# A change to a kernel

A Trainium2 kernel in Tile for eight cores. Each change is traced through the code before it is run; then its result is given, and at the end why.

## The inputs

From the reference program:

~~~python
D_MODEL = 2048
BATCH = 1
SEQ = 256
DEPTH = 2
CHUNK = 64
Q_BLOCK = 128
SB_HEADS = 6
SB_HEAD_DIM = 128
SB_WIDTH = SB_HEADS * SB_HEAD_DIM
SSM_WIDTH = D_MODEL // 4
SSM_GROUP = 16
SSM_GROUPS = SSM_WIDTH // SSM_GROUP
SSM_STATE = 64
DSA_HEADS = 6
DSA_HEAD_DIM = 128
DSA_WIDTH = DSA_HEADS * DSA_HEAD_DIM
IDX_HEADS = 16
IDX_DIM = 64
DSA_MAX_TOPK = 256
REL_BUCKETS = 32
REL_MAX_DIST = 128
D_MIX = SB_WIDTH + SSM_WIDTH + DSA_WIDTH
D_FF = 5504
CONV_WIDTH = 3
N_MOD = 6
LN_EPS = 1e-5
DEEPNORM_ALPHA = (2 * DEPTH) ** 0.25
DEEPNORM_BETA = (8 * DEPTH) ** -0.25
IN_SIZES = (SB_WIDTH, SB_WIDTH, SB_WIDTH, SSM_WIDTH, DSA_WIDTH, DSA_WIDTH, DSA_WIDTH,
            IDX_HEADS * IDX_DIM, IDX_DIM, IDX_HEADS)
IN_COLS = sum(IN_SIZES)
IN_SPLIT_POINTS = tuple(int(s) for s in np.cumsum(IN_SIZES)[:-1])
kernel_name = "hybrid_sb_s5_dsa_deepnorm_adaln_trunk"
~~~

## The kernel

This version passes the check below. Parts that the changes do not touch are left out, as marked.

~~~python
import math
from itertools import islice
import ml_dtypes
import numpy as np
import concourse.bass as bass
from concourse import mybir
BF = mybir.dt.bfloat16
F32 = mybir.dt.float32
AF = mybir.ActivationFunctionType
OP = mybir.AluOpType
AX = mybir.AxisListType
SYNC = mybir.DependencyInfo(mybir.DependencyClass.Sync, mybir.DependencyReason.DATA)
P = 128
T = 256
D = 2048
KT = 16
NFF = 688
NEG = -1e30
ALPHA = 4.0 ** 0.25
SC = 128 ** -0.5
EPS = 1e-5
MAGIC = 12582912.0
CORE = ("core_a", "core_b", "hbm")
GROUPS = [list(range(8))]
Q_OFF = dict(sbq=0, sbk=768, sbv=1536, ssm=2304, dq=2816, dk=3584, dv=4352, iq=5120, ik=6144, iw=6208)
# ... lines 26 to 39 left out
def _bucket(rel):
    n = abs(rel)
    b = n if n < 8 else 8 + sum(n >= x for x in (12, 16, 23, 32, 46, 64, 91))
    return b + (16 if rel > 0 else 0)
def _consts():
# ... lines 45 to 56 left out
    tau = np.tile(np.arange(T, dtype=np.float32)[None], (P, 1))
# ... lines 58 to 69 left out
    own = np.zeros((8, P, P), np.float32)
    pc = np.zeros((8, P, 513), np.float32)
# ... lines 72 to 80 left out
def kernel(tc, ins, outs):
    nc = tc.nc
    pe, dve, act, pool, sp = nc.tensor, nc.vector, nc.scalar, nc.gpsimd, nc.sync
    pid = nc.partition_id()
# ... lines 85 to 87 left out
    own_d = nc.inline_tensor(own_np, "cst_own")
    pc_d = nc.inline_tensor(pc_np, "cst_pc")
    def within(v, hi):
        return nc.s_assert_within(v, 0, hi, skip_runtime_bounds_check_because="the core index is in range(8)")
    head = within(pid - (pid >= 6) - (pid >= 7) * (pid - 6), 5)
    isx = pid >= 6
    bias_scr = nc.dram_tensor("bias_scr", [P, 511], BF)
    def coll(out, in_, stream, **pat):
        with tc.collective(replica_groups=GROUPS, shared_outs=[out], sems=1, stream=stream) as cc:
            inc = cc.remote_dma_broadcast_einops(out, in_, remote_sem=cc.sems[0], **pat)
            cc.wait_inc(cc.sems[0], inc, acquire=[out])
    with (
        tc.sbuf_pool(name="cst", bufs=1) as cst,
        tc.sbuf_pool(name="wts", bufs=1) as wp,
        tc.sbuf_pool(name="work", bufs=1) as wk,
        tc.psum_pool(name="ps", bufs=1) as psp,
        nc.allow_non_contiguous_dma(reason="small parameter loads"),
    ):
        def psum(shape=(P, 512), dtype=F32, tag="mm", name="psmm"):
            return psp.tile(list(shape), dtype, tag=tag, bufs=4 if tag == "mm" else 2, name=name)
        def ptr(shape, dtype=BF):
            return psp.tile(list(shape), dtype, tag="tr", bufs=2, name="pstr")
        def tt(o, a, b, op, eng=dve):
            eng.tensor_tensor(o, a, b, op)
        c16 = cst.tile([16, 128], BF, name="c16")
        sp.dma_start(out=c16[:], in_=ins["c"][0].rearrange("(k p) -> k p", p=128))
        rbc = cst.tile([32, 1], BF, name="rbc")
        pool.dma_start(out=rbc[:], in_=ins["rel_bias"][:, bass.ds(head, 1)])
        pc = cst.tile([P, 513], F32, name="pc")
        own = cst.tile([P, P], BF, name="own")
        cb = cst.tile([P, 1280], BF, name="cb")
        act.dma_start(out=cb[:], in_=cb_d[:, :])
        barow = cst.tile([12, 256], BF, name="barow")
        act.dma_start(out=barow[:], in_=ins["b_ada"][:, :].rearrange("l (m f) -> (l m) f", m=6)[:, bass.ds(pid * 256, 256)])
        ident, negu, negones = cb[:, 0:128], cb[:, 128:256], cb[:, 256:384]
        sbneg, onehot = cb[:, 384:768], cb[0:32, 768:1279]
        NB = 12
        chain = []
        def wdma(out, in_):
            i = sp.dma_start(out=out, in_=in_)
            if len(chain) >= 4:
                tc.add_manual_dep(i.ins, chain[-4].ins.name, SYNC, reason="bounded weight prefetch")
            chain.append(i)
        def cols(dst, src, off, n):
            parts = 4 if n >= 256 else 2
            kk = KT // parts
            for h in range(parts):
                wdma(dst[:, h * kk:(h + 1) * kk, :], src[h * kk * P:(h + 1) * kk * P, bass.ds(off, n)].rearrange("(k p) f -> p k f", p=P))
        def ld_ada(t, l, m):
            cols(t[:, :, 0:256], ins["w_ada"][l], pid * 256 + m * D, 256)
        def ld_win0(t, l):
            cols(t[:, :, 0:64], ins["w_in"][l], pid * 64 + Q_OFF["ssm"], 64)
            cols(t[:, :, 64:128], ins["w_in"][l], Q_OFF["ik"], 64)
        def ld_winq(t, l, half):
            for j, nm in enumerate((("dq", "dk"), ("sbq", "sbk"))[half]):
                base = Q_OFF[nm]
                off = pid * 128 + base + isx * (Q_OFF["iq"] + 128 * (2 * half + j) - base - 768) + (pid >= 7) * 384
                cols(t[:, :, 128 * j:128 * j + 128], ins["w_in"][l], within(off, 6208 - 128), 128)
        def ld_winv(t, l):
            cols(t[:, :, 0:128], ins["w_in"][l], head * 128 + Q_OFF["sbv"], 128)
            cols(t[:, :, 128:256], ins["w_in"][l], head * 128 + Q_OFF["dv"], 128)
            cols(t[:, :, 256:272], ins["w_in"][l], Q_OFF["iw"], 16)
        def ld_wout(t, l, i):
            f = t[:].rearrange("p k f -> p (k f)")
            if i == 0:
                wdma(out=f[:, 0:D], in_=ins["w_out"][l, bass.ds(head * 128, 128), :])
                wdma(out=f[:, D:2 * D], in_=ins["w_out"][l, bass.ds(head * 128 + 1280, 128), :])
            else:
                wdma(out=f[0:64, 0:D], in_=ins["w_out"][l, bass.ds(pid * 64 + 768, 64), :])
        def ld_wup(t, l, i):
            src = ins["w_up"][l]
            if i < 4:
                cols(t[:, :, 0:256], src, pid * NFF + (i // 2) * 256 + (i % 2) * 5504, 256)
            elif i == 4:
                cols(t[:, :, 0:128], src, pid * NFF + 512, 128)
                cols(t[:, :, 128:256], src, pid * NFF + 512 + 5504, 128)
            else:
                cols(t[:, :, 0:48], src, pid * NFF + 640, 48)
                cols(t[:, :, 48:112], src, pid * NFF + 6128, 64)
        def ld_wdn(t, l, i):
            f = t[:].rearrange("p k f -> p (k f)")
            src = ins["w_down"][l]
            for j in range(2):
                k = 2 * i + j
                n = P if k < 5 else 48
                wdma(out=f[0:n, j * D:(j + 1) * D], in_=src[k * P:k * P + n, :])
        stream = []
        for l in range(2):
            if l == 0:
                stream += [(("ada", 0, m), ld_ada, (0, m)) for m in (0, 1)]
            stream += [(("win", l, 0), ld_win0, (l,)), (("win", l, 1), ld_winq, (l, 0)), (("win", l, 2), ld_winq, (l, 1)), (("win", l, 3), ld_winv, (l,))]
            stream += [(("ada", l, m), ld_ada, (l, m)) for m in (2, 3, 4, 5)]
            stream += [(("wout", l, i), ld_wout, (l, i)) for i in range(2)]
            if l == 0:
                stream += [(("ada", 1, m), ld_ada, (1, m)) for m in (0, 1)]
            stream += [(("wup", l, i), ld_wup, (l, i)) for i in range(6)]
            stream += [(("wdn", l, i), ld_wdn, (l, i)) for i in range(3)]
        W = {}
        pos = dict(next=0, done=0)
        def fill(limit=99):
            while pos["next"] < min(len(stream), pos["done"] + NB, limit):
                key, fn, args = stream[pos["next"]]
                W[key] = wp.tile([P, KT, 272], BF, tag="w", bufs=NB, name="w_" + "_".join(map(str, key)))
                fn(W[key], *args)
                pos["next"] += 1
        def done(*key):
            assert stream[pos["done"]][0] == key, (stream[pos["done"]][0], key)
            pos["done"] += 1
            fill()
        fill(2)
        xin = [wk.tile([P, D], BF, tag=f"recv{m}", name=f"xin{m}") for m in range(2)]
# ... lines 199 to 201 left out
        cf = cst.tile([P, 572], F32, name="cf")
# ... lines 203 to 205 left out
        a_re = cst.tile([P, 4], BF, name="a_re")
        a_im = cst.tile([P, 4], BF, name="a_im")
        ldt = cst.tile([P, 4], BF, name="ldt")
        pool.dma_start(out=a_re[:], in_=ins["ssm_a_re"].rearrange("l (i g) p -> (g p) (l i)", i=2))
        pool.dma_start(out=a_im[:], in_=ins["ssm_a_im"].rearrange("l (i g) p -> (g p) (l i)", i=2))
        for g in range(2):
            src = ins["ssm_log_dt"]
            pool.dma_start(
                out=ldt[64 * g:64 * g + 64, :],
                in_=src[:, :].rearrange("l (i g) -> g (l i)", g=2)[g:g + 1, :].to_broadcast([64, 4]),
            )
        b_re = cst.tile([P, 4, 16], BF, name="b_re")
        b_im = cst.tile([P, 4, 16], BF, name="b_im")
        pool.dma_start(out=b_re[:], in_=ins["ssm_b_re"].rearrange("l (i g) p h -> (g p) (l i) h", i=2))
        pool.dma_start(out=b_im[:], in_=ins["ssm_b_im"].rearrange("l (i g) p h -> (g p) (l i) h", i=2))
        c_re = cst.tile([64, 2, 64], BF, name="c_re")
        c_im = cst.tile([64, 2, 64], BF, name="c_im")
        pool.dma_start(out=c_re[:], in_=ins["ssm_c_re"].rearrange("l g h p -> (g h) l p"))
        pool.dma_start(out=c_im[:], in_=ins["ssm_c_im"].rearrange("l g h p -> (g h) l p"))
        eps_t = cst.tile([P, 1], F32, name="eps_t")
        dve.memset(eps_t[:], EPS)
        mhalf = cst.tile([P, 1], F32, name="mhalf")
# ... lines 228 to 230 left out
        cond = cst.tile([P, KT], BF, name="cond")
        csg = cst.tile([P, KT], F32, name="csg")
        act.activation(csg[:], condp[:], AF.Tanh, scale=0.5)
        dve.scalar_tensor_tensor(csg[:], csg[:], 1.0, condp[:], OP.add, OP.mult)
        dve.tensor_scalar(cond[:], csg[:], 0.5, None, OP.mult)
        bap = ptr([P, 2, 12])
        for j in range(2):
            pe.transpose(bap[:, j, :], barow[:, j * P:(j + 1) * P], ident[0:12, 0:12])
        ba = cst.tile([P, 2, 12], F32, name="ba")
        dve.tensor_copy(ba[:], bap[:])
        modn = {l: cst.tile([P, 6, KT], F32, name=f"modn{l}") for l in range(2)}
        def ada(l, ms, stream):
            n = len(ms)
            ps = ptr([P, n * 2], F32)
            for i, m in enumerate(ms):
                w = W["ada", l, m]
                for j in range(2):
                    for k in range(KT):
                        pe.matmul(ps[:, 2 * i + j:2 * i + j + 1], lhsT=w[:, k, j * P:(j + 1) * P], rhs=cond[:, k:k + 1],
                                  start=(k == 0), stop=(k == KT - 1))
                done("ada", l, m)
            loc = cst.tile([P, n, 2], F32, name=f"mloc{l}{ms[0]}")
            dve.tensor_tensor(
                loc[:], ps[:].rearrange("p (m j) -> p m j", j=2),
                ba[:, :, l * 6 + ms[0]:l * 6 + ms[0] + n].rearrange("p j m -> p m j"), OP.add)
            allm = cst.tile([P, 8, n * 2], F32, name=f"mall{l}{ms[0]}")
            coll(allm[:], loc[:].rearrange("p m j -> p (m j)"), stream, repeat="R p f -> S p R f")
            for i, m in enumerate(ms):
                last = dve.tensor_scalar(
                    modn[l][:, m, :].rearrange("p (r j) -> p r j", j=2), allm[:, :, 2 * i:2 * i + 2],
                    0.0 if m in (0, 3) else 1.0, None, OP.add)
            return last
        gate0 = ada(0, [0, 1], "ada")
        u0 = [wk.tile([P, KT, P], BF, tag=f"ug{m}", name=f"u0{m}") for m in range(2)]
        xT = [wk.tile([P, KT, P], BF, tag=f"part{m}", name=f"xT{m}") for m in range(2)]
        for m in range(2):
            for k in range(0, KT, 4):
                tp = ptr([P, 4, P])
                for j in range(4):
# ... lines 270 to 274 left out
        for m in range(2):
            for k in range(KT):
                if k % 4 == 3:
                    act.activation(u0[m][:, k, :], xT[m][:, k, :], AF.Identity, scale=modn[0][:, 1, k:k + 1], bias=modn[0][:, 0, k:k + 1])
                else:
                    dve.tensor_scalar(u0[m][:, k, :], xT[m][:, k, :], modn[0][:, 1, k:k + 1], modn[0][:, 0, k:k + 1], OP.mult, OP.add)
        def late(eng, out, in_):
            i = eng.dma_start(out=out, in_=in_)
            tc.add_manual_dep(i.ins, gate0.ins.name, SYNC, reason="small loads behind the first exchange")
        dskb = cst.tile([64, 4], BF, name="dskb")
        late(pool, dskb[:, 0:2], ins["ssm_d"].rearrange("l g h -> (g h) l"))
        late(pool, dskb[:, 2:4], ins["b_glu"].rearrange("l f -> f l"))
        late(pool, pc[:], pc_d[bass.ds(pid, 1), :, :].rearrange("o p f -> (o p) f"))
        flag, adm = pc[:, 0:1], pc[0:16, 1:513].rearrange("p (m t) -> p m t", m=2)
        late(pool, own[:], own_d[bass.ds(pid, 1), :, :].rearrange("o p f -> (o p) f"))
        wglu = cst.tile([64, 2, 8, 64], BF, name="wglu")
        for l in range(2):
            late(pool, wglu[:, l], ins["w_glu"][l].rearrange("(r p) f -> p r f", p=64))
        lnrow = cst.tile([P, P], BF, name="lnrow")
        for t, nm in enumerate(("ln1_g", "ln1_b", "ln2_g", "ln2_b")):
            late(pool, lnrow[t * 32:(t + 1) * 32, :], ins[nm][:, :].rearrange("l (k p) -> (l k) p", p=P))
        cwT = []
        for l in range(2):
            cw = wk.tile([4, 11 * P], BF, tag=f"recv{l}", name=f"cw{l}")
            dve.memset(cw[:, 1328:1408], 0.0)
            for dst, off, n in ((0, 0, 640), (640, 5504, 640), (1280, 640, 48), (1344, 6144, 48)):
                late(pool, cw[0:3, dst:dst + n], ins["conv_w"][l][:, bass.ds(pid * NFF + off, n)])
                late(pool, cw[3:4, dst:dst + n], ins["conv_b"][l:l + 1, bass.ds(pid * NFF + off, n)])
            cwT.append(cw)
        def ct(name, shape=(P, 4)):
            return cst.tile(list(shape), F32, name=name)
        dt = ct("s_dt")
        act.activation(dt[:], ldt[:], AF.Exp)
        dtar, mag, th = ct("s_dtar"), ct("s_mag"), ct("s_th")
        tt(dtar[:], dt[:], a_re[:], OP.mult)
# ... lines 310 to 312 left out
        cosT = cst.tile([P, 4, T], BF, name="cosT")
        sinT = cst.tile([P, 4, T], BF, name="sinT")
        ab_re, ab_im = ct("s_abre"), ct("s_abim")
        TWO_PI = 6.2831845
        for li in range(4):
            ph = wk.tile([P, T], F32, tag=f"r{li % 2}", name="ph")
            dve.tensor_scalar(ph[:], tau, th[:, li:li + 1], None, OP.mult)
            for dst, one, shift in ((sinT, ab_im, 0.0), (cosT, ab_re, 0.25)):
                src = ph
                if shift:
                    src = wk.tile([P, T], F32, tag=f"sq{li % 2}", name="ph2")
                    dve.tensor_scalar(src[:], ph[:], shift, None, OP.add)
                rn = wk.tile([P, T], F32, tag=f"rl{li % 2}", name="rn")
                dve.tensor_scalar(rn[:], src[:], MAGIC, MAGIC, OP.add, OP.subtract)
                tt(rn[:], src[:], rn[:], OP.subtract)
                act.activation(dst[:, li, :], rn[:], AF.Sin, scale=TWO_PI)
                act.activation(one[:, li:li + 1], rn[:, 1:2], AF.Sin, scale=TWO_PI)
        tt(ab_re[:], ab_re[:], mag[:], OP.mult)
# ... lines 331 to 333 left out
        tt(tmp[:], a_im[:], a_im[:], OP.mult)
        tt(den[:], den[:], tmp[:], OP.add)
        dve.reciprocal(den[:], den[:])
        dve.tensor_scalar(nr[:], ab_re[:], -1.0, None, OP.add)
        tt(f_re[:], nr[:], a_re[:], OP.mult)
        tt(tmp[:], ab_im[:], a_im[:], OP.mult)
        tt(f_re[:], f_re[:], tmp[:], OP.add)
        tt(f_re[:], f_re[:], den[:], OP.mult)
        tt(f_im[:], ab_im[:], a_re[:], OP.mult)
# ... lines 343 to 345 left out
        bb = [cst.tile([P, 4, 16], F32, name=f"bb{r}") for r in range(2)]
        t16 = cst.tile([P, 4, 16], F32, name="t16")
# ... lines 348 to 353 left out
        tt(t16[:], b_re[:], fi_b, OP.mult)
        tt(bb[1][:], bb[1][:], t16[:], OP.add)
        bbT = cst.tile([64, 2, 2, 2, P], BF, name="bbT")
        cT = cst.tile([P, 2, 2, 3, 64], BF, name="cT")
        def ssm_setup(l):
            pb = ptr([64, 4, P])
            for r in range(2):
                bm = wk.tile([P, 2, 4, 16], BF, tag="bm", bufs=2, name="bm")
                for i in range(2):
                    tt(bm[:, i], bb[r][:, 2 * l + i, :].unsqueeze(1).to_broadcast([P, 4, 16]),
                       bmb[:, 4 * i:4 * i + 4].unsqueeze(2).to_broadcast([P, 4, 16]), OP.mult)
                    pe.transpose(pb[:, 2 * r + i, :], bm[:, i].rearrange("p g h -> p (g h)"), ident)
            dve.tensor_copy(bbT[:, l].rearrange("p r i f -> p (r i) f"), pb[:])
            pcx = ptr([P, 4, 64])
            for r, csrc in enumerate((c_re, c_im)):
                cm = wk.tile([64, 4, 64], BF, tag="cm", bufs=2, name="cm")
                tt(cm[:], csrc[:, l, :].unsqueeze(1).to_broadcast([64, 4, 64]),
                   bmc.unsqueeze(2).to_broadcast([64, 4, 64]), OP.mult)
                for i in range(2):
                    pe.transpose(pcx[:, 2 * r + i, :], cm[:, 2 * i:2 * i + 2, :].rearrange("p h f -> p (h f)"), ident[0:64, 0:64])
            dve.tensor_copy(cT[:, l, :, 0, :], pcx[:, 0:2, :])
            dve.tensor_scalar(cT[:, l, :, 1, :], pcx[:, 0:2, :], -1.0, None, OP.mult)
            dve.tensor_scalar(cT[:, l, :, 2, :], pcx[:, 2:4, :], -1.0, None, OP.mult)
        dsk = cst.tile([64, 4], F32, name="dsk")
        dve.tensor_copy(dsk[:, 0:2], dskb[:, 0:2])
        dve.tensor_scalar(dsk[:, 2:4], dskb[:, 2:4], 0.5, None, OP.mult)
        magt = []
        for l in range(2):
            mt = cst.tile([P, 2, P], F32, name=f"magt{l}")
            for i in range(2):
                pool.memset(mt[:, i, 0:1], 0.0)
                pool.tensor_scalar(mt[:, i, 1:P], tau[:, 1:P], 0.0, mag[:, 2 * l + i:2 * l + i + 1], OP.mult, OP.add)
            magt.append(mt)
        rbias = cst.tile([P, 2, T], BF, name="rbias")
        def bias_setup():
            rb32 = cst.tile([32, P], BF, name="rb32")
            dve.tensor_copy(rb32[:], rbc[:].to_broadcast([32, P]))
            bvp = psum()
            pe.matmul(bvp[:, 0:511], lhsT=rb32[:], rhs=onehot, start=True, stop=True)
            bv = wk.tile([P, 512], BF, tag="r0", name="bv")[:, 0:511]
            dve.tensor_copy(bv[:], bvp[:, 0:511])
            pool.dma_start(out=bias_scr[:, :], in_=bv[:])
            for qb in range(2):
                pool.dma_start(out=rbias[:, qb, :], in_=bass.AP(bias_scr, 255 - 128 * qb, [[510, P], [1, T]]))
        def conv_setup(l):
            pt = ptr([P, 11, 4])
            for i in range(11):
                pe.transpose(pt[:, i, :], cwT[l][:, i * P:(i + 1) * P], ident[0:4, 0:4])
            ctile = cst.tile([P, 11, 4], F32, name=f"cwT{l}")
            dve.tensor_copy(ctile[:], pt[:])
            dve.tensor_scalar(ctile[:, 5:10], ctile[:, 5:10], 0.5, None, OP.mult)
            dve.tensor_scalar(ctile[64:112, 10], ctile[64:112, 10], 0.5, None, OP.mult)
            cwT[l] = ctile
        lnT = cst.tile([P, 4, 2, KT], F32, name="lnT")
        def ln_setup():
            lnp = ptr([P, P])
            pe.transpose(lnp[:], lnrow[:], ident)
            dve.tensor_copy(lnT[:].rearrange("p t l k -> p (t l k)"), lnp[:])
        class U0:
            def __init__(self, t):
                self.t = t
            def natural(self, m):
                pass
            def rhs(self, k):
                return self.t[:, k, :]
            lhs = rhs
        class UG:
            def __init__(self, t):
                self.t = t
            def rhs(self, k):
                return self.t[:, :, (k % 2) * 8 + k // 2, :]
            def natural(self, m):
                self.n = wk.tile([P, KT, 8, 16], BF, tag=f"part{m}", name="unat")
                dve.tensor_copy(self.n[:].rearrange("p k r a -> p r k a"), self.t[:])
            def lhs(self, k):
                return self.n[:, (k % 2) * 8 + k // 2].rearrange("p r a -> p (r a)")
        def ln_rows(nm, l):
            t = cst.tile([P, T], BF, name=f"{nm}_{l}r")
            late(pool, t[:], bass.AP(ins[nm], l * D, [[T, 8], [0, 16], [1, T]]))
            return t
        xob = wk.tile([P, 2, T], BF, tag="az", name="xob")
        xv = ins["x"][0].rearrange("(m t) (q f) -> q m t f", m=2, q=8)
        for m in range(2):
            late(pool, xob[:, m, :], xv[:, m, bass.ds(pid * 16, 16), :])
        xa = []
        for m in range(2):
            t = wk.tile([P, T], F32, tag=f"xa{m}", bufs=2, name=f"xa{m}")
            dve.tensor_copy(t[:], xob[:, m, :])
            xa.append(t)
        def gate_rows(l, mod, name):
            g = wk.tile([P, 2, 8, 16], F32, tag="gexp", name="gexp")
            dve.tensor_copy(g[:], modn[l][:, mod, :].rearrange("p (q j) -> p j q", j=2).unsqueeze(3).to_broadcast([P, 2, 8, 16]))
            ps = psum([P, T])
            for j in range(2):
                pe.matmul(ps[:, j * P:(j + 1) * P], lhsT=g[:, j].rearrange("p q t -> p (q t)"), rhs=identf,
                          start=(j == 0), stop=(j == 1), skip_group_check=True)
            t = wk.tile([P, T], F32, tag=name, name=name)
            act.copy(t[:], ps[:])
            return t
        def mod_scale(l, sc_m, sh_m, gsl, bsl, name):
            s = wk.tile([P, KT], F32, tag="ms", bufs=2, name=f"s{name}")
            t = wk.tile([P, KT], F32, tag="mt", bufs=2, name=f"t{name}")
            sv = s[:].rearrange("p (j q) -> p j q", j=2)
            tv = t[:].rearrange("p (j q) -> p j q", j=2)
            nat = lambda ap: ap.rearrange("p (q j) -> p j q", j=2)
            sc, sh = nat(modn[l][:, sc_m, :]), nat(modn[l][:, sh_m, :])
            dve.tensor_tensor(sv, nat(gsl), sc, OP.mult)
            dve.tensor_tensor(tv, nat(bsl), sc, OP.mult)
            dve.tensor_tensor(tv, tv, sh, OP.add)
            return s, t
        mm = lambda o, a, b, st, sp_: pe.matmul(o, lhsT=a, rhs=b, start=st, stop=sp_, skip_group_check=True)
        W2 = lambda key, l, i, c0, n: W[key, l, i // 2][:].rearrange("p k f -> p (k f)")[:, (i % 2) * D + c0:(i % 2) * D + c0 + n]
        def proj(m, lhs_list, w, box):
            part = wk.tile([P, 8, T], BF, tag=f"part{m}", name=f"part{m}")
            n = len(lhs_list)
            pss = [psum() for _ in range(4)]
            for i, (lf, kk) in enumerate(lhs_list):
                if i < n - 2:
                    for q in range(4):
                        pe.matmul(pss[q][:], lhsT=lf, rhs=w(i, q * 512, 512)[0:kk, :], start=(i == 0), stop=False)
                    yield
            for q in range(4):
                for i in (n - 2, n - 1):
                    lf, kk = lhs_list[i]
                    pe.matmul(pss[q][:], lhsT=lf, rhs=w(i, q * 512, 512)[0:kk, :], start=(i == 0), stop=(i == n - 1))
                dst = part[:, 2 * q:2 * q + 2, :].rearrange("p b f -> p (b f)")
                if q % 2:
                    act.copy(dst, pss[q][:])
                else:
                    dve.tensor_copy(dst, pss[q][:])
            yield
            recv = wk.tile([P, 8, T], BF, tag=f"recv{m}", name=f"recv{m}")
            coll(recv[:], part[:], f"rs{m}", rearrange="R (S a) b c -> S (b a) R c")
            box["recv"] = recv
            yield
        def norm(m, box, gate, xa_m, s_t, t_t, grow, brow, last):
            recv = box["recv"]
            r = wk.tile([P, T], F32, tag=f"r{m}", name="r")
            st = wk.tile([P, 2], F32, tag="st", bufs=2, name="st")
            ps = psum([P, T])
            for R in range(8):
                pe.matmul(ps[:], lhsT=ident, rhs=recv[:, R, :], start=(R == 0), stop=(R == 7))
            dve.tensor_tensor(r[:], ps[:], gate[:], OP.mult)
            dve.scalar_tensor_tensor(r[:], xa_m[:], ALPHA, r[:], OP.mult, OP.add, accum_out=st[:, 0:1])
            sq = wk.tile([P, T], F32, tag=f"sq{m}", name="sq")
            act.activation(sq[:], r[:], AF.Square, accum_out=st[:, 1:2])
            yield
            pst = ptr([P, 2], F32)
            pe.matmul(pst[:], lhsT=bo, rhs=st[:], start=True, stop=True)
            sm = wk.tile([P, 4], F32, tag="sm", bufs=2, name="sm")
            dve.tensor_copy(sm[:, 0:2], pst[:])
            dve.scalar_tensor_tensor(sm[:, 2:3], sm[:, 0:1], sm[:, 0:1], sm[:, 1:2], OP.mult, OP.subtract)
            dve.tensor_scalar(sm[:, 3:4], sm[:, 2:3], -1.0, EPS, OP.mult, OP.add)
            pool.tensor_tensor(sm[:, 3:4], sm[:, 3:4], mhalf[:], OP.pow)
            if not last:
                nb = wk.tile([P, T], BF, tag=f"nb{m}", name="nb")
# ... lines 510 to 514 left out
                um = wk.tile([P, KT, 16], F32, tag=f"sq{m}", name="um")
                tt(um[:], tp[:].rearrange("p j (q t) -> p (j q) t", q=8), s_t[:].unsqueeze(2).to_broadcast([P, KT, 16]), OP.mult)
                ub = wk.tile([P, KT, 16], BF, tag=f"ub{m}", name="ub")
                tt(ub[:], um[:], t_t[:].unsqueeze(2).to_broadcast([P, KT, 16]), OP.add)
                ug = wk.tile([P, 8, KT, 16], BF, tag=f"ug{m}", name="ug")
                coll(ug[:].rearrange("p r k t -> p r (k t)"), ub[:].rearrange("p k t -> p (k t)"), f"ag{m}", repeat="R p f -> S p R f")
                box["u"] = UG(ug)
                yield
                nx = wk.tile([P, T], F32, tag=f"xa{m}", bufs=2, name="xa")
                dve.tensor_scalar(nx[:], r[:], sm[:, 0:1], sm[:, 3:4], OP.subtract, OP.mult)
                tt(nx[:], nx[:], grow[:], OP.mult)
                tt(nx[:], nx[:], brow[:], OP.add)
                box["x"] = nx
                yield
                return
            nf = wk.tile([P, T], F32, tag=f"sq{m}", name="nf")
            dve.tensor_scalar(nf[:], r[:], sm[:, 0:1], sm[:, 3:4], OP.subtract, OP.mult)
            tt(nf[:], nf[:], grow[:], OP.mult)
            yo = wk.tile([P, T], BF, tag=f"nb{m}", name="yo")
            tt(yo[:], nf[:], brow[:], OP.add)
            fin = wk.tile([P, 8, T], BF, tag=f"ug{m}", name="fin")
            coll(fin[:], yo[:], f"ag{m}", repeat="R p f -> S p R f")
            ov = outs[0][0].rearrange("(m r a) (q f) -> m q a r f", m=2, r=8, q=8)
            for q in range(8):
                (sp, act)[q % 2].dma_start(out=ov[m, q], in_=fin[q * 16:q * 16 + 16])
        allrows = [{nm: ln_rows(nm, l) for nm in ("ln1_g", "ln1_b", "ln2_g", "ln2_b")} for l in range(2)]
        hf = lambda m: slice(m * P, (m + 1) * P)
        def step(g, n=1):
            for _ in range(n):
                next(g, None)
        def fin(*gs):
            gs = list(gs)
            while gs:
                for g in list(gs):
                    try:
                        next(g)
                    except StopIteration:
                        gs.remove(g)
        order = tc.manual_schedule(engines={mybir.EngineType.PE})
        order.__enter__()
        U = [U0(u0[0]), U0(u0[1])]
        prev = None
        for l in range(2):
            rows = allrows[l]
            us = wk.tile([64, T], BF, name="us")
            kx = wk.tile([P, T], BF, name="kx")
            tb = wk.tile([P, 4, T], BF, name="tb")
            vn = wk.tile([P, 2, 256], BF, name="vn")
            iw = wk.tile([P, 2, 16], BF, name="iw")
            sbo = wk.tile([P, T], BF, name="sbo")
            dso = wk.tile([P, T], BF, name="dso")
            so = wk.tile([64, T], BF, name="so")
            carry = []
            st8 = [dict(), dict()]
            def qblocks(m):
                pb = psum([P, 4, P])
                for b in range(4):
                    for k in range(KT):
                        pe.matmul(pb[:, b, :], lhsT=W["win", l, 1 + b // 2][:, k, P * (b % 2):P * (b % 2) + P], rhs=U[m].rhs(k),
                                  start=(k == 0), stop=(k == KT - 1))
                    if b < 3:
                        yield
                qs = wk.tile([P, 8, 4, 16], BF, tag="qs", bufs=2, name="qs")
                dve.tensor_copy(qs[:, :, 0:2], pb[:, 0:2].rearrange("p b (s a) -> p s b a", a=16))
                act.copy(qs[:, :, 2:4], pb[:, 2:4].rearrange("p b (s a) -> p s b a", a=16))
                qr = wk.tile([P, 8, 64], BF, tag="qr", bufs=2, name="qr")
# ... lines 581 to 585 left out
            def keys(m):
                p5 = psum([P, P])
                for k in range(KT):
                    pe.matmul(p5[:], lhsT=W["win", l, 0][:, k, 0:128], rhs=U[m].rhs(k), start=(k == 0), stop=(k == KT - 1))
                act.copy(us[:, hf(m)], p5[0:64, :])
                act.copy(kx[64:128, hf(m)], p5[64:128, :])
                dve.tensor_copy(kx[0:64, hf(m)], p5[64:128, :])
                yield
            def values(m):
                U[m].natural(m)
                pv = psum([P, 272])
                for k in range(KT):
                    pe.matmul(pv[:], lhsT=U[m].lhs(k), rhs=W["win", l, 3][:, k, :], start=(k == 0), stop=(k == KT - 1))
                act.copy(iw[:, m, :], pv[:, 256:272])
                act.copy(vn[:, m, :], pv[:, 0:256])
                yield
            def scores(m):
                n = P * (m + 1)
                pw = ptr([P, 16], F32)
                pe.matmul(pw[:], lhsT=own[:], rhs=iw[:, m, :], start=True, stop=True)
                wm = wk.tile([P, 2, 16], F32, tag="wm", bufs=2, name="wm")
                tt(wm[:], hmask, pw[:].unsqueeze(1).to_broadcast([P, 2, 16]), OP.mult)
                wsel = wk.tile([P, 2], F32, tag="wsel", bufs=2, name="wsel")
                dve.reduce_sum(wsel[:], wm[:], AX.X)
                selw = wk.tile([P, 2, 16], F32, tag="selw", bufs=2, name="selw")
# ... lines 611 to 613 left out
                for par in range(2):
# ... lines 615 to 618 left out
                    t = wk.tile([P, n], F32, tag=f"rl{par}", name="rl")
# ... lines 620 to 628 left out
                work = wk.tile([16, n], F32, tag="work", name="work")
                tt(work[:], sc_ps[:], adm[:, m, 0:n], OP.add)
                yield
                for _ in range(8):
                    m8 = wk.tile([16, 8], F32, tag="m8", bufs=2, name="m8")
# ... lines 634 to 636 left out
                nm = wk.tile([16, n], BF, tag="nm", name="nm")
                dve.tensor_scalar(nm[:], work[:], -2.5e38, NEG, OP.is_gt, OP.mult)
                nmask = wk.tile([P, n], BF, tag=f"nmask{m}", name="nmask")
# ... lines 640 to 642 left out
            def ssm(m):
# ... lines 644 to 647 left out
                bu = wk.tile([P, 2, 2, P], BF, tag="bu", name="bu")
# ... lines 649 to 651 left out
                st_ = lambda nm: wk.tile([P, 2, P], BF, tag=nm, name=nm)
# ... lines 653 to 659 left out
                g = [wk.tile([P, 2, P], BF, tag=f"sg{r}", bufs=2, name="sg") for r in range(2)]
                for r, x in enumerate((x1, x3)):
                    if m:
                        c = wk.tile([P, 2], F32, tag="sc", bufs=2, name="sc")
# ... lines 664 to 679 left out
                ys = wk.tile([64, P], F32, tag="ys", name="ys")
                dve.scalar_tensor_tensor(ys[:], us[:, hf(m)], dsk[:, l:l + 1], yp[:], OP.mult, OP.add)
                y2 = wk.tile([64, P], F32, tag="y2", name="y2")
# ... lines 683 to 689 left out
                yg = wk.tile([64, P], BF, tag="yg", bufs=2, name="yg")
                tt(yg[:], y2[:], ys[:], OP.mult)
                yall = wk.tile([64, 8, P], BF, tag="yall", bufs=2, name="yall")
# ... lines 693 to 697 left out
                sg = wk.tile([64, P], F32, tag="y2", name="sgl")
# ... lines 699 to 702 left out
            def stick(m):
# ... lines 704 to 709 left out
                az = wk.tile([P, n], F32, tag="az", name="az")
# ... lines 711 to 713 left out
                spl = wk.tile([P, n], BF, tag="spl", name="spl")
# ... lines 715 to 719 left out
                wt = wk.tile([P, n], BF, tag="wt", name="wt")
# ... lines 721 to 727 left out
            def sparse(m):
# ... lines 729 to 734 left out
                sx = wk.tile([P, 4], F32, tag="sx", bufs=2, name="sx")
                dve.reduce_max(sx[:, 0:1], lg[:], AX.X, negate=True)
                pn = wk.tile([P, n], BF, tag="pn", name="pn")
                act.activation(pn[:], lg[:], AF.Exp, bias=sx[:, 0:1], accum_out=sx[:, 1:2])
                dve.reciprocal(sx[:, 2:3], sx[:, 1:2])
                dve.tensor_scalar(pn[:], pn[:], sx[:, 2:3], flag, OP.mult, OP.mult)
                yield
                pT = ptr([P, n])
                for kb in range(m + 1):
                    pe.transpose(pT[:, hf(kb)], pn[:, hf(kb)], ident)
                pts = wk.tile([P, n], BF, tag="pts", name="pts")
# ... lines 746 to 751 left out
                yield
            def outp(m, box):
                lst = [(sbo[:, hf(m)], P), (so[:, hf(m)], 64), (dso[:, hf(m)], P)]
                return proj(m, lst, lambda i, c0, n: W2("wout", l, (0, 2, 1)[i], c0, n), box)
            hT = wk.tile([P, 6, T], BF, tag="hT", name="hT")
            tails = wk.tile([P, 11, 2], F32, tag="tails", name="tails")
            dve.memset(tails[:], 0.0)
            def up(m, UF):
                def conv(key, col, i, np_):
                    ps = psum([P, P + 2])
                    for k in range(KT):
                        pe.matmul(ps[0:np_, 2:P + 2], lhsT=W["wup", l, key][:, k, col:col + np_], rhs=UF.rhs(k), start=(k == 0), stop=(k == KT - 1))
                    dve.tensor_copy(ps[0:np_, 0:2], tails[0:np_, i, :])
                    dst = wk.tile([P, P], F32, tag="cv", bufs=4, name="cv")
                    w = lambda j: cwT[l][0:np_, i, j:j + 1]
                    act.activation(dst[0:np_, :], ps[0:np_, 2:P + 2], AF.Identity, scale=w(2), bias=w(3))
                    dve.scalar_tensor_tensor(dst[0:np_, :], ps[0:np_, 1:P + 1], w(1), dst[0:np_, :], OP.mult, OP.add)
                    dve.scalar_tensor_tensor(dst[0:np_, :], ps[0:np_, 0:P], w(0), dst[0:np_, :], OP.mult, OP.add)
                    if m == 0:
                        act.copy(tails[0:np_, i, :], ps[0:np_, P:P + 2])
                    return dst
                for i in (5, 0, 1, 2, 3, 4):
                    np_ = P if i < 5 else 48
# ... lines 775 to 779 left out
                    else:
                        cg = conv(5, 0, 10, 112)
                        cv = wk.tile([P, P], F32, tag="cv", bufs=4, name="cvl")
                        dve.tensor_copy(cv[0:48, :], cg[64:112, :])
                    sg = wk.tile([P, P], F32, tag="sgf", bufs=2, name="sgf")
                    act.activation(sg[0:np_, :], cg[0:np_, :], AF.Tanh, scale=0.5)
                    dve.scalar_tensor_tensor(sg[0:np_, :], sg[0:np_, :], 1.0, cg[0:np_, :], OP.add, OP.mult)
                    tt(hT[0:np_, i, hf(m)], sg[0:np_, :], cv[0:np_, :], OP.mult)
                    yield
            def down(m, box):
                ks = (5, 0, 1, 2, 3, 4)
                lst = [(hT[0:(P if i < 5 else 48), i, hf(m)], P if i < 5 else 48) for i in ks]
                return proj(m, lst, lambda i, c0, n: W2("wdn", l, ks[i], c0, n), box)
            q = [qblocks(m) for m in range(2)]
            ix = [scores(m) for m in range(2)]
            sm_ = [ssm(m) for m in range(2)]
            sb = [stick(m) for m in range(2)]
            ds = [sparse(m) for m in range(2)]
            if l == 0:
                for b in range(2):
# ... lines 800 to 812 left out
                fin(ix[0], islice(sm_[0], 3))
                step(ix[1], 2)
                step(sb[0], 2)
                step(sm_[1], 4)
                ln_setup()
                conv_setup(0)
                conv_setup(1)
                ssm_setup(1)
            else:
                step(q[0], 2)
                step(prev)
                step(q[0])
                step(prev)
# ... lines 826 to 828 left out
                U[1] = box2[1]["u"]
                xa[1] = box2[1]["x"]
                fin(values(0))
                step(sm_[0], 4)
# ... lines 833 to 843 left out
            for i in range(4):
                done("win", l, i)
            if l == 1:
                ada(l, [2, 3, 4, 5], "ada")
            fin(islice(ix[1], 2), islice(sm_[1], 3))
            step(sb[1])
            fin(islice(ix[1], 1), sm_[0])
            fin(islice(ix[1], 3), ds[0])
            box1 = [dict(act=True), {}]
            box2 = [{}, {}]
# ... lines 854 to 856 left out
            if l == 0:
                ada(l, [2, 3, 4, 5], "ada")
            gate_m = gate_rows(l, 2, "gate_m")
            gate_f = gate_rows(l, 5, "gate_f")
            s1, t1 = mod_scale(l, 4, 3, lnT[:, 0, l, :], lnT[:, 1, l, :], "f")
            ln1 = [norm(m, box1[m], gate_m, xa[m], s1, t1, rows["ln1_g"], rows["ln1_b"], False) for m in range(2)]
            fin(ln1[0])
            fin(sm_[1])
            fin(ds[1])
            fin(outp(1, box1[1]))
            done("wout", l, 0)
            done("wout", l, 1)
            u0_ = up(0, box1[0]["u"])
            step(u0_, 2)
# ... lines 871 to 873 left out
            step(u0_, 1)
            fin(ln1[1])
            fin(u0_)
            xa = [box1[0]["x"], box1[1]["x"]]
            fin(down(0, box2[0]))
            if l == 0:
                ada(1, [0, 1], "ada")
                s2, t2 = mod_scale(1, 1, 0, lnT[:, 2, 0, :], lnT[:, 3, 0, :], "m")
            else:
                s2 = t2 = None
            ln2 = [norm(m, box2[m], gate_f, xa[m], s2, t2, rows["ln2_g"], rows["ln2_b"], l == 1) for m in range(2)]
            u1_ = up(1, box1[1]["u"])
            step(u1_, 2)
# ... lines 887 to 892 left out
            for i in range(6):
                done("wup", l, i)
            fin(down(1, box2[1]))
            for i in range(3):
                done("wdn", l, i)
            if l == 0:
                U = [box2[0]["u"], None]
                xa = [box2[0]["x"], None]
                prev = ln2[1]
            else:
# ... lines 903 to 905 left out
~~~

## The check

Each version is built for the chip and then run in the instruction-level simulator with its race detector on. The run must end, and the outputs must be finite and agree with the reference within bounds. A version can fail by a data race, a semaphore race, a deadlock, NaN or inf, wrong values, a read of memory that it has not written, or a refusal by the build. The simulator fills memory that was never written with NaN and refuses most reads of bytes that still belong to an earlier tile. Tile gives a tile its slot at its first write; tiles of one tag take their slots in the order in which the code first writes them, while other ready work may be reordered; a deadlock over slots is found when the kernel is built. The race detector takes semaphore waits and drains, with what follows from them, as order. Queue order serves between TensorE's matmuls and transposes, except in the row-tile case below; on another engine it does not order a compute instruction's write after an earlier compute instruction's read, whatever the distance. It also counts as data races, when nothing orders them, two engines on one PSUM bank and 32-partition quadrant, reads included; two matmuls from different row tiles of one tiling mode into one bank and quadrant; and two Pool instructions in which different Q7 cores both read or both write the same 16 partitions, the cores being counted from each operand's start partition. A wait on an engine's compute instruction covers its earlier compute instructions. Most reads of SBUF or PSUM bytes last written under another tensor's name are refused, padding included.

## Change 1, to the kernel above

~~~diff
--- before.py
+++ after.py
@@ -171,6 +171,39 @@
                 k = 2 * i + j
                 n = P if k < 5 else 48
                 wdma(out=f[0:n, j * D:(j + 1) * D], in_=src[k * P:k * P + n, :])
+        dskb = cst.tile([64, 4], BF, name="dskb")
+        wglu = cst.tile([64, 2, 8, 64], BF, name="wglu")
+        flag, adm = pc[:, 0:1], pc[0:16, 1:513].rearrange("p (m t) -> p m t", m=2)
+        lnrow = cst.tile([P, P], BF, name="lnrow")
+        xob = cst.tile([P, 2, T], BF, name="xob")
+        cwT = [None, None]
+        allrows = [{}, {}]
+        def ld_mix():
+            sp.dma_start(out=own[:], in_=own_d[bass.ds(pid, 1), :, :].rearrange("o p f -> (o p) f"))
+            sp.dma_start(out=pc[:], in_=pc_d[bass.ds(pid, 1), :, :].rearrange("o p f -> (o p) f"))
+            sp.dma_start(out=dskb[:, 0:2], in_=ins["ssm_d"].rearrange("l g h -> (g h) l"))
+            sp.dma_start(out=dskb[:, 2:4], in_=ins["b_glu"].rearrange("l f -> f l"))
+            for l in range(2):
+                sp.dma_start(out=wglu[:, l], in_=ins["w_glu"][l].rearrange("(r p) f -> p r f", p=64))
+        def ld_ln(l):
+            if l == 0:
+                for t, nm in enumerate(("ln1_g", "ln1_b", "ln2_g", "ln2_b")):
+                    sp.dma_start(out=lnrow[t * 32:(t + 1) * 32, :], in_=ins[nm][:, :].rearrange("l (k p) -> (l k) p", p=P))
+                xv = ins["x"][0].rearrange("(m t) (q f) -> q m t f", m=2, q=8)
+                for m in range(2):
+                    sp.dma_start(out=xob[:, m, :], in_=xv[:, m, bass.ds(pid * 16, 16), :])
+            for nm in ("ln1_g", "ln1_b", "ln2_g", "ln2_b"):
+                t = cst.tile([P, T], BF, name=f"{nm}_{l}r")
+                sp.dma_start(out=t[:], in_=bass.AP(ins[nm], l * D, [[T, 8], [0, 16], [1, T]]))
+                allrows[l][nm] = t
+        def ld_conv(l):
+            cw = wk.tile([4, 11 * P], BF, tag=f"recv{l}", name=f"cw{l}")
+            pool.memset(cw[:, 1328:1408], 0.0)
+            for dst, off, n in ((0, 0, 640), (640, 5504, 640), (1280, 640, 48), (1344, 6144, 48)):
+                sp.dma_start(out=cw[0:3, dst:dst + n], in_=ins["conv_w"][l][:, bass.ds(pid * NFF + off, n)])
+                sp.dma_start(out=cw[3:4, dst:dst + n], in_=ins["conv_b"][l:l + 1, bass.ds(pid * NFF + off, n)])
+            cwT[l] = cw
+        hooks = {("win", 0, 3): (ld_mix,), ("wout", 0, 1): (lambda: ld_ln(0), lambda: ld_conv(0), lambda: ld_conv(1)), ("wup", 0, 5): (lambda: ld_ln(1),)}
         stream = []
         for l in range(2):
             if l == 0:
@@ -189,6 +222,8 @@
                 key, fn, args = stream[pos["next"]]
                 W[key] = wp.tile([P, KT, 272], BF, tag="w", bufs=NB, name="w_" + "_".join(map(str, key)))
                 fn(W[key], *args)
+                for h in hooks.get(key, ()):
+                    h()
                 pos["next"] += 1
         def done(*key):
             assert stream[pos["done"]][0] == key, (stream[pos["done"]][0], key)
@@ -256,11 +291,10 @@
             allm = cst.tile([P, 8, n * 2], F32, name=f"mall{l}{ms[0]}")
             coll(allm[:], loc[:].rearrange("p m j -> p (m j)"), stream, repeat="R p f -> S p R f")
             for i, m in enumerate(ms):
-                last = dve.tensor_scalar(
+                dve.tensor_scalar(
                     modn[l][:, m, :].rearrange("p (r j) -> p r j", j=2), allm[:, :, 2 * i:2 * i + 2],
                     0.0 if m in (0, 3) else 1.0, None, OP.add)
-            return last
-        gate0 = ada(0, [0, 1], "ada")
+        ada(0, [0, 1], "ada")
         u0 = [wk.tile([P, KT, P], BF, tag=f"ug{m}", name=f"u0{m}") for m in range(2)]
         xT = [wk.tile([P, KT, P], BF, tag=f"part{m}", name=f"xT{m}") for m in range(2)]
         for m in range(2):
@@ -278,29 +312,6 @@
                     act.activation(u0[m][:, k, :], xT[m][:, k, :], AF.Identity, scale=modn[0][:, 1, k:k + 1], bias=modn[0][:, 0, k:k + 1])
                 else:
                     dve.tensor_scalar(u0[m][:, k, :], xT[m][:, k, :], modn[0][:, 1, k:k + 1], modn[0][:, 0, k:k + 1], OP.mult, OP.add)
-        def late(eng, out, in_):
-            i = eng.dma_start(out=out, in_=in_)
-            tc.add_manual_dep(i.ins, gate0.ins.name, SYNC, reason="small loads behind the first exchange")
-        dskb = cst.tile([64, 4], BF, name="dskb")
-        late(pool, dskb[:, 0:2], ins["ssm_d"].rearrange("l g h -> (g h) l"))
-        late(pool, dskb[:, 2:4], ins["b_glu"].rearrange("l f -> f l"))
-        late(pool, pc[:], pc_d[bass.ds(pid, 1), :, :].rearrange("o p f -> (o p) f"))
-        flag, adm = pc[:, 0:1], pc[0:16, 1:513].rearrange("p (m t) -> p m t", m=2)
-        late(pool, own[:], own_d[bass.ds(pid, 1), :, :].rearrange("o p f -> (o p) f"))
-        wglu = cst.tile([64, 2, 8, 64], BF, name="wglu")
-        for l in range(2):
-            late(pool, wglu[:, l], ins["w_glu"][l].rearrange("(r p) f -> p r f", p=64))
-        lnrow = cst.tile([P, P], BF, name="lnrow")
-        for t, nm in enumerate(("ln1_g", "ln1_b", "ln2_g", "ln2_b")):
-            late(pool, lnrow[t * 32:(t + 1) * 32, :], ins[nm][:, :].rearrange("l (k p) -> (l k) p", p=P))
-        cwT = []
-        for l in range(2):
-            cw = wk.tile([4, 11 * P], BF, tag=f"recv{l}", name=f"cw{l}")
-            dve.memset(cw[:, 1328:1408], 0.0)
-            for dst, off, n in ((0, 0, 640), (640, 5504, 640), (1280, 640, 48), (1344, 6144, 48)):
-                late(pool, cw[0:3, dst:dst + n], ins["conv_w"][l][:, bass.ds(pid * NFF + off, n)])
-                late(pool, cw[3:4, dst:dst + n], ins["conv_b"][l:l + 1, bass.ds(pid * NFF + off, n)])
-            cwT.append(cw)
         def ct(name, shape=(P, 4)):
             return cst.tile(list(shape), F32, name=name)
         dt = ct("s_dt")
@@ -427,19 +438,6 @@
                 dve.tensor_copy(self.n[:].rearrange("p k r a -> p r k a"), self.t[:])
             def lhs(self, k):
                 return self.n[:, (k % 2) * 8 + k // 2].rearrange("p r a -> p (r a)")
-        def ln_rows(nm, l):
-            t = cst.tile([P, T], BF, name=f"{nm}_{l}r")
-            late(pool, t[:], bass.AP(ins[nm], l * D, [[T, 8], [0, 16], [1, T]]))
-            return t
-        xob = wk.tile([P, 2, T], BF, tag="az", name="xob")
-        xv = ins["x"][0].rearrange("(m t) (q f) -> q m t f", m=2, q=8)
-        for m in range(2):
-            late(pool, xob[:, m, :], xv[:, m, bass.ds(pid * 16, 16), :])
-        xa = []
-        for m in range(2):
-            t = wk.tile([P, T], F32, tag=f"xa{m}", bufs=2, name=f"xa{m}")
-            dve.tensor_copy(t[:], xob[:, m, :])
-            xa.append(t)
         def gate_rows(l, mod, name):
             g = wk.tile([P, 2, 8, 16], F32, tag="gexp", name="gexp")
             dve.tensor_copy(g[:], modn[l][:, mod, :].rearrange("p (q j) -> p j q", j=2).unsqueeze(3).to_broadcast([P, 2, 8, 16]))
@@ -494,7 +492,7 @@
             for R in range(8):
                 pe.matmul(ps[:], lhsT=ident, rhs=recv[:, R, :], start=(R == 0), stop=(R == 7))
             dve.tensor_tensor(r[:], ps[:], gate[:], OP.mult)
-            dve.scalar_tensor_tensor(r[:], xa_m[:], ALPHA, r[:], OP.mult, OP.add, accum_out=st[:, 0:1])
+            dve.scalar_tensor_tensor(r[:], xa_m, ALPHA, r[:], OP.mult, OP.add, accum_out=st[:, 0:1])
             sq = wk.tile([P, T], F32, tag=f"sq{m}", name="sq")
             act.activation(sq[:], r[:], AF.Square, accum_out=st[:, 1:2])
             yield
@@ -524,7 +522,7 @@
                 dve.tensor_scalar(nx[:], r[:], sm[:, 0:1], sm[:, 3:4], OP.subtract, OP.mult)
                 tt(nx[:], nx[:], grow[:], OP.mult)
                 tt(nx[:], nx[:], brow[:], OP.add)
-                box["x"] = nx
+                box["x"] = nx[:]
                 yield
                 return
             nf = wk.tile([P, T], F32, tag=f"sq{m}", name="nf")
@@ -537,7 +535,7 @@
             ov = outs[0][0].rearrange("(m r a) (q f) -> m q a r f", m=2, r=8, q=8)
             for q in range(8):
                 (sp, act)[q % 2].dma_start(out=ov[m, q], in_=fin[q * 16:q * 16 + 16])
-        allrows = [{nm: ln_rows(nm, l) for nm in ("ln1_g", "ln1_b", "ln2_g", "ln2_b")} for l in range(2)]
+        xa = [xob[:, m, :] for m in range(2)]
         hf = lambda m: slice(m * P, (m + 1) * P)
         def step(g, n=1):
             for _ in range(n):
~~~

### Trace

1. The hunks in order.
 - Hunk 1 adds `dskb`, `wglu`, `lnrow`, `xob` in `cst`. `xob` leaves `wk` tag `az`; the others were already in `cst`. It also adds the views `flag, adm`, the lists `cwT`, `allrows`, the functions `ld_mix`, `ld_ln`, `ld_conv`, and `hooks` keyed by stream entries. All these loads now use `sp`, and the `cw` memset moves from `dve` to `pool`.
 - Hunk 2: `fill` calls the hooks after a weight load is traced.
 - Hunk 3: `ada` no longer returns `last`; `gate0` goes.
 - Hunk 4 removes `late`, its loads and the old `cwT` loop.
 - Hunk 5 removes `ln_rows`, the old `xob` and the F32 `xa` copies.
 - Hunks 6 and 7: `xa_m` becomes an AP, and `box["x"] = nx[:]`.
 - Hunk 8: `xa` becomes two views of `xob`.

2. Stream positions for layer 0: ada0-0 is 0, ada0-1 is 1, win 0..3 are 2..5, ada 2..5 are 6..9, wout 0 and 1 are 10 and 11, ada1-0 and ada1-1 are 12 and 13, wup 0..5 are 14..19, wdn 20..22. The hook keys match entries 5, 11 and 19. `fill(2)` takes entries 0 and 1 only, so no hook fires there. At the latest, `done("ada", 0, 0)` sets done=1 and fills to index 12. This traces `ld_mix`, `ld_ln(0)` and both `ld_conv` calls. The loads of `own`, `pc`, `dskb`, `wglu`, `lnrow`, `xob` and the layer 0 rows are therefore traced before `dve.tensor_copy(dsk[:, 0:2], dskb[:, 0:2])`, `ln_setup()`, `conv_setup(0)` and the norms.

3. Can `allrows[1]` be empty when layer 1 reads it? Entry 19 is filled once done+12 exceeds 19, so at done=8. Layer 0 calls done twice in the first `ada`, four times for `win`, and four times in `ada(l, [2, 3, 4, 5], "ada")`; the eighth call traces `ld_ln(1)`. Layer 1 takes `rows["ln1_g"]` much later, and `rows` refers to the dict itself. The suspicion closes there.

4. Does a hook disturb the fill loop? The hooks call neither `fill` nor `done`, and `pos["next"] += 1` follows them, so each fires once. `ld_conv` has its own `l`; the lambdas capture no loop variable. The tile names `{nm}_{l}r` and `cw{l}` are the former ones.

5. The tag `recv{l}` has one slot. `xin{m}` uses it, then `cw{l}`, then `recv`. Before, `cw` was written in the code after the transposes of `xin`. Now `pool.memset(cw[:, 1328:1408], 0.0)` is traced before those transposes. Lines 199 to 201 are left out; they follow the `xin` allocation and a load of `xin` must stand ahead of its readers. If they hold it, the slot goes to `xin` first and `cw` second. That placement cannot be read, and the verdict does not rest on an order against it.

6. With `xin` first, can the wait of `cw` on `xin` form a cycle? The release of `xin` needs its transposes. They need `ident`, loaded on `act`, the `xin` data, and `tr` slots. The `tr` slots are freed by the reads of `condp`, by `bap`'s copy, by the `loc` add of `ada`, and by the copies into `xT`. None of these reads `cw`.

7. What if Pool sat at the memset in code order, with the exchange of `ada` behind it, and the `xT` copies behind the `modn` writes on the same engine? Then the transposes would stop after two `tr` slots and a cycle would exist. But Tile assigns a slot at the first write, and ready work may pass a first write that has no slot. The exchange depends on `loc`, and the transposes and copies on `xin`, `ident` and the `tr` slots of step 6, none of them on `cw`. There is always something ready ahead of `cw`, so the placed order contains the release before the memset. The same argument serves the `sp` DMAs into `cw`: they wait for the slot of `xin`, and the two into 1344:1392 also follow the memset by dependence on overlapping columns, while the later weight DMAs carry their own dependencies. The weights of `ada(0, [0, 1])`, entries 0 and 1, are ahead of all hooks. No cycle follows from the printed lines.

8. Third tenant of the slot: `recv` in `proj` is written by `coll(recv[:], part[:], ...)`. The readers of `cw` are the transposes in `conv_setup(0)` and `conv_setup(1)`, called in layer 0 right after `ln_setup()`. The printed `outp` calls and their exchange stand after that, and lines 854 to 856, left out, come later still. Code order stays `xin`, `cw`, `recv`.

9. Is `cw` wholly written? Columns 0:640, 640:1280, 1280:1328 and 1344:1392 come from DMA on rows 0:3 and row 3. The memset gives 1328:1408 on all four rows, which covers the gap 1328:1344 and the tail 1392:1408. The transposes read 0:1408. All 4 by 1408 elements are written under the name `cw`. The memset has start partition 0 and four partitions, so it involves one Q7 core's range, and two-byte `memset` in SBUF on Pool is ordinary.

10. Removed waits: `late` tied each small load to `gate0`, with the reason "small loads behind the first exchange". The destinations are fresh `cst` tiles, except `cw`, whose reuse is ordered by the slot, and the old `xob` in `az`, which no longer uses that slot. No access relied on the gate for its data, because each reader depends on its own load. Nor does the DMA issue order on `sp` need to mean completion order: the readers wait on the writes themselves.

11. Moving loads from `pool` to `sp`: the Trainium skill's DMA page states that a cast during DMA belongs to the GpSimd path only. So is any source dtype different from its tile? `pc` is F32 and `pc` in `_consts` is built as `np.float32`. `dskb`, `wglu`, `lnrow`, `xob`, the rows and `cw` are BF; `c`, `w_in`, `w_ada` and `b_ada` reach BF tiles through `sp` or `act` in the passing code, so inputs of that kind are BF, but the dtypes of `ssm_d`, `ln*`, `conv_*` and `b_glu` are not printed. `own` is BF while `np.zeros((8, P, P), np.float32)` builds it; the conversion, if any, is in lines 72 to 80, left out. `cb` is BF from an inline tensor and goes over `act`, and `ml_dtypes` is imported, which is in keeping with a host conversion. This remains open, without evidence of a fault.

12. Descriptor counts on `sp`: the same DMA page gives a limit of 65,535 per engine. `dskb` has 64 by 2 single elements; the row broadcasts have 128 runs of 512 bytes; `cw` has three rows at most. All are far below it. The runtime offsets use `pid`, which `sp` already uses in `ld_wup`, and the spans `pid * NFF + 6144` plus 48 end at 4816+6192=11008, exactly 2 times 5504.

13. `xob` as `xa_m`: `dve.scalar_tensor_tensor(r[:], xa_m, ALPHA, r[:], ...)` takes a BF `[P, 256]` input beside an F32 one, both from partition 0. The engine computes in FP32, so a BF value gives the same number as its former F32 copy. In later norms `xa_m` is `nx[:]`, and `xa[1] = box2[1]["x"]` carries the AP on. `norm` lines 510 to 514 are left out; the printed uses are all converted. Both halves of `xob` are written before the two layer 0 norms. With one fewer tenant of each `xa{m}` tag, no slot tightens.

14. Space: `xob` adds 2 × 256 × 2 = 1024 bytes per partition in `cst`, while `az` keeps its F32 size. The growth is small, and the total cannot be formed with tiles left out.

15. `flag` and `adm` are AP views of `pc`, created before its write; only the reads in `scores`, `stick` and `sparse` count, after `ld_mix`. No printed line still uses `gate0` or `late`.

16. Weighing: no printed line yields a fault. The riskiest new access is the early-traced write of `cw` into the slot of `xin`; it closes because the reads of `xin` depend on nothing from `cw`. Second is the unseen dtype of `own_d` on `sp`. The forecast is a pass.

Verdict before the run: it passes the check (chance of passing: 80 in 100).

### Result

The version passed the check.

## Why change 1 passed

A near version deadlocked:

~~~text
concourse.bass_interp.DeadlockException: Deadlock detected!
Tile tails_2351 (needed by I-2352, InstMemset from kernel.py::756) is waiting for a slot of tag 'tails' (without tag= or offset=, a tile's tag is its name) of pool 'work' (bufs=1); all of that tag's slots are held by tails_548.
Tile cw1_1027 (needed by I-1028, InstMemset from kernel.py::201) is waiting for a slot of tag 'cwrow' of pool 'work' (bufs=1); all of that tag's slots are held by cw0_208.
Tile az_868 (needed by I-869, InstActivation from kernel.py::709) is waiting for a slot of tag 'az' (without tag= or offset=, a tile's tag is its name) of pool 'work' (bufs=1); all of that tag's slots are held by xob_126.
[cut]
~~~

From that version to this one:

~~~diff
--- before.py
+++ after.py
@@ -176,5 +176,5 @@
         flag, adm = pc[:, 0:1], pc[0:16, 1:513].rearrange("p (m t) -> p m t", m=2)
         lnrow = cst.tile([P, P], BF, name="lnrow")
-        xob = wk.tile([P, 2, T], BF, tag="az", name="xob")
+        xob = cst.tile([P, 2, T], BF, name="xob")
         cwT = [None, None]
         allrows = [{}, {}]
@@ -198,5 +198,5 @@
                 allrows[l][nm] = t
         def ld_conv(l):
-            cw = wk.tile([4, 11 * P], BF, tag="cwrow", name=f"cw{l}")
+            cw = wk.tile([4, 11 * P], BF, tag=f"recv{l}", name=f"cw{l}")
             pool.memset(cw[:, 1328:1408], 0.0)
             for dst, off, n in ((0, 0, 640), (640, 5504, 640), (1280, 640, 48), (1344, 6144, 48)):
@@ -204,5 +204,5 @@
                 sp.dma_start(out=cw[3:4, dst:dst + n], in_=ins["conv_b"][l:l + 1, bass.ds(pid * NFF + off, n)])
             cwT[l] = cw
-        hooks = {("win", 0, 3): (ld_mix,), ("wout", 0, 1): (lambda: ld_ln(0), lambda: ld_conv(0)), ("wup", 0, 5): (lambda: ld_ln(1),)}
+        hooks = {("win", 0, 3): (ld_mix,), ("wout", 0, 1): (lambda: ld_ln(0), lambda: ld_conv(0), lambda: ld_conv(1)), ("wup", 0, 5): (lambda: ld_ln(1),)}
         stream = []
         for l in range(2):
@@ -815,5 +815,5 @@
                 ln_setup()
                 conv_setup(0)
-                ld_conv(1)
+                conv_setup(1)
                 ssm_setup(1)
             else:
@@ -876,5 +876,4 @@
             fin(down(0, box2[0]))
             if l == 0:
-                conv_setup(1)
                 ada(1, [0, 1], "ada")
                 s2, t2 = mod_scale(1, 1, 0, lnT[:, 2, 0, :], lnT[:, 3, 0, :], "m")
~~~

The change could most easily have broken in the slots of the small tiles whose loads now sit in the weight stream. The first line below keeps it right; the second also differs from the near version, but nothing shown proves that it was needed.

`xob = cst.tile([P, 2, T], BF, name="xob")` gives `xob` bytes of its own. It must live until both layer 0 norms, since `xa = [xob[:, m, :] for m in range(2)]` is now their operand. The F32 copies that used to end its life early are gone. In the near version it held the single slot of tag `az`, which `stick` needs before those norms. The message shows it: `az_868` waits, and `xob_126` holds.

`cw = wk.tile([4, 11 * P], BF, tag=f"recv{l}", name=f"cw{l}")` puts the two `cw` in different slots, and both hooks write them early. Both are read in `conv_setup(0)` and `conv_setup(1)`, before `proj` first writes `recv`. The near version put both in the one slot `cwrow`; there `cw1_1027` waits on `cw0_208`. `cw0` is released after `conv_setup(0)`, so that wait and the one on `tails_548` are likely consequences of the blocked `az`, whose own wait needs layer 0 norms that depend on `stick`.

The deciding rule is that a slot is held until its tile's last access, here a read; the message shows the waiter and the holder, and the last reader comes from the code.

On a chip. No chip run of this version is shown, and a pass in the simulator leaves that open.

The trace in hindsight. The forecast was right. Step 13 holds the deciding fact only in passing: both halves of `xob` are read in the layer 0 norms; step 14 counts its move out of `az` only as space, and step 10 only notes that it "no longer uses that slot". The trace never asked what that long life would do to `az`; it ranked `cw` riskiest instead.

Step 8 is false in one point: lines 854 to 856 do not come later still than the printed `outp` call, `fin(outp(1, box1[1]))`; they stand before it, though after `conv_setup(1)`, so its conclusion is unharmed. In step 13, "the printed uses are all converted" holds on recount, as does the span 4816+6192=11008 in step 12 and entry 19 at done=8 in step 3.

Step 7 rested on a general claim about ready work, and steps 5 and 8 on left-out lines 199 to 201 and 854 to 856. The pass settles the doubt about dtypes on `sp` in step 11, and shows that the slot order in steps 5 to 8 does no harm.

To carry over. When a staged copy is dropped and a loaded tile becomes the direct operand of a later stage, check whether any other tile of its single-slot tag must be written before that last read.
